# Spreading the high/low split of the attention output over the units of the first merge step, on ScalarE and VectorE

A Trainium2 kernel in raw Bass, reviewed for correctness before it was run.

## The reference

~~~python
import jax, jax.numpy as jnp
from jax import lax
import numpy as np
D_MODEL = 2048
BATCH = 1
SEQ = 256
DEPTH = 1
SSM_EXPAND = 2
D_INNER = SSM_EXPAND * D_MODEL
SSM_HEAD_DIM = 64
SSM_HEADS = D_INNER // SSM_HEAD_DIM
SSM_GROUPS = 8
SSM_STATE = 128
SSM_CONV = 4
SSM_CHUNK = 128
SSM_GN = SSM_GROUPS * SSM_STATE
SSM_CONV_DIM = D_INNER + 2 * SSM_GN
ATTN_HEADS = 32
ATTN_KV_HEADS = 4
ATTN_HEAD_DIM = 64
ATTN_GROUP = ATTN_HEADS // ATTN_KV_HEADS
ATTN_WIDTH = ATTN_HEADS * ATTN_HEAD_DIM
KV_WIDTH = ATTN_KV_HEADS * ATTN_HEAD_DIM
WINDOW = 128
N_BRANCH = 2
D_FF = 5632
FFN_CONV = 3
NORM_EPS = 1e-5
IN_SPLITS = (D_INNER, D_INNER + SSM_CONV_DIM, D_INNER + SSM_CONV_DIM + SSM_HEADS,
             D_INNER + SSM_CONV_DIM + SSM_HEADS + ATTN_WIDTH,
             D_INNER + SSM_CONV_DIM + SSM_HEADS + ATTN_WIDTH + KV_WIDTH,
             D_INNER + SSM_CONV_DIM + SSM_HEADS + ATTN_WIDTH + 2 * KV_WIDTH)
IN_PROJ_DIM = D_INNER + SSM_CONV_DIM + SSM_HEADS + ATTN_WIDTH + 2 * KV_WIDTH + N_BRANCH * D_MODEL
kernel_name = "hybrid_ssd_swa_gated_convffn"
def rms_norm(x, w):
    xf = x.astype(jnp.float32)
    y = xf * lax.rsqrt(jnp.mean(xf * xf, axis=-1, keepdims=True) + NORM_EPS)
    return (y * w.astype(jnp.float32)).astype(x.dtype)
def causal_dwconv(x, w, b):
    k, c = w.shape
    y = lax.conv_general_dilated(x, w[:, None, :].astype(x.dtype), window_strides=(1,),
                                 padding=[(k - 1, 0)], dimension_numbers=('NWC', 'WIO', 'NWC'),
                                 feature_group_count=c)
    return y + b.astype(x.dtype)
def ssd_chunked(xh, dt, a, bm, cm):
    f32 = jnp.float32
    b, s, h, p = xh.shape
    g, n = bm.shape[-2:]
    r = h // g
    l = SSM_CHUNK
    c = s // l
    x = (xh.astype(f32) * dt[..., None]).reshape(b, c, l, g, r, p)
    ad = (dt * a).reshape(b, c, l, g, r).transpose(0, 3, 4, 1, 2)
    bc = bm.astype(f32).reshape(b, c, l, g, n)
    cc = cm.astype(f32).reshape(b, c, l, g, n)
    a_cum = jnp.cumsum(ad, axis=-1)
    causal = jnp.tril(jnp.ones((l, l), dtype=bool))
    seg = a_cum[..., :, None] - a_cum[..., None, :]
    decay = jnp.exp(jnp.where(causal, seg, -jnp.inf))
    cb = jnp.einsum('bclgn,bcsgn->bcgls', cc, bc)
    y_diag = jnp.einsum('bcgls,bgrcls,bcsgrp->bclgrp', cb, decay, x)
    decay_states = jnp.exp(a_cum[..., -1:] - a_cum)
    chunk_states = jnp.einsum('bclgn,bgrcl,bclgrp->cbgrpn', bc, decay_states, x)
    chunk_decay = jnp.exp(a_cum[..., -1]).transpose(3, 0, 1, 2)
    def step(state, inp):
        st_c, dec_c = inp
        return state * dec_c[..., None, None] + st_c, state
    init = jnp.zeros((b, g, r, p, n), f32)
    _, prev_states = lax.scan(step, init, (chunk_states, chunk_decay))
    y_off = jnp.einsum('bclgn,cbgrpn,bgrcl->bclgrp', cc, prev_states, jnp.exp(a_cum))
    return (y_diag + y_off).reshape(b, s, h, p)
def sliding_window_attention(q, k, v, sinks):
    f32 = jnp.float32
    b, s, _ = q.shape
    nb = s // WINDOW
    qb = q.reshape(b, nb, WINDOW, ATTN_KV_HEADS, ATTN_GROUP, ATTN_HEAD_DIM)
    kb = k.reshape(b, nb, WINDOW, ATTN_KV_HEADS, ATTN_HEAD_DIM)
    vb = v.reshape(b, nb, WINDOW, ATTN_KV_HEADS, ATTN_HEAD_DIM)
    shift = ((0, 0), (1, 0), (0, 0), (0, 0), (0, 0))
    kcat = jnp.concatenate([jnp.pad(kb[:, :-1], shift), kb], axis=2)
    vcat = jnp.concatenate([jnp.pad(vb[:, :-1], shift), vb], axis=2)
    scores = jnp.einsum('bnqkrd,bnjkd->bkrnqj', qb, kcat).astype(f32) * (ATTN_HEAD_DIM ** -0.5)
    qi = jnp.arange(WINDOW)[:, None]
    kj = jnp.arange(2 * WINDOW)[None, :]
    dist = (qi - kj + WINDOW)
    key_pos = jnp.arange(nb)[:, None, None] * WINDOW - WINDOW + kj[None]
    valid = (dist >= 0) & (dist < WINDOW) & (key_pos >= 0)
    slopes = jnp.exp2(-8.0 / ATTN_HEADS * jnp.arange(1, ATTN_HEADS + 1, dtype=f32))
    bias = -slopes.reshape(ATTN_KV_HEADS, ATTN_GROUP)[:, :, None, None, None] * dist.astype(f32)
    logits = jnp.where(valid, scores + bias, -jnp.inf)
    sink = sinks.astype(f32).reshape(1, ATTN_KV_HEADS, ATTN_GROUP, 1, 1, 1)
    m = jnp.maximum(jnp.max(logits, axis=-1, keepdims=True), sink)
    pexp = jnp.exp(logits - m)
    probs = pexp / (jnp.sum(pexp, axis=-1, keepdims=True) + jnp.exp(sink - m))
    out = jnp.einsum('bkrnqj,bnjkd->bnqkrd', probs.astype(v.dtype), vcat)
    return out.reshape(b, s, ATTN_WIDTH)
def token_mixer(u, w_in, ssm_conv_w, ssm_conv_b, dt_bias, a_log, d_skip, ssm_norm_w,
                attn_sinks, w_ssm_out, w_attn_out, w_o):
    f32 = jnp.float32
    b, s, _ = u.shape
    z, xbc, dt_raw, q, k, v, gate_logits = jnp.split(u @ w_in, IN_SPLITS, axis=-1)
    xbc = jax.nn.silu(causal_dwconv(xbc, ssm_conv_w, ssm_conv_b))
    xs, bm, cm = jnp.split(xbc, (D_INNER, D_INNER + SSM_GN), axis=-1)
    dt = jax.nn.softplus(dt_raw.astype(f32) + dt_bias.astype(f32))
    a = -jnp.exp(a_log.astype(f32))
    xh = xs.reshape(b, s, SSM_HEADS, SSM_HEAD_DIM)
    y = ssd_chunked(xh, dt, a, bm.reshape(b, s, SSM_GROUPS, SSM_STATE),
                    cm.reshape(b, s, SSM_GROUPS, SSM_STATE))
    y = y + d_skip.astype(f32)[:, None] * xh.astype(f32)
    gs = D_INNER // SSM_GROUPS
    y = y.reshape(b, s, SSM_GROUPS, gs) * jax.nn.silu(z.astype(f32)).reshape(b, s, SSM_GROUPS, gs)
    y = y * lax.rsqrt(jnp.mean(y * y, axis=-1, keepdims=True) + NORM_EPS)
    y = (y.reshape(b, s, D_INNER) * ssm_norm_w.astype(f32)).astype(u.dtype)
    y_ssm = y @ w_ssm_out
    y_attn = sliding_window_attention(q, k, v, attn_sinks) @ w_attn_out
    g_ssm, g_attn = jnp.split(jax.nn.sigmoid(gate_logits), N_BRANCH, axis=-1)
    return (g_ssm * y_ssm + g_attn * y_attn) @ w_o
def conv_ffn(u, w_ffn_in, ffn_conv_w, ffn_conv_b, w_ffn_out):
    gate, val = jnp.split(u @ w_ffn_in, 2, axis=-1)
    h = jax.nn.gelu(causal_dwconv(gate, ffn_conv_w, ffn_conv_b), approximate=False) * val
    return h @ w_ffn_out
def setup_inputs(seed: int = 0) -> dict:
    key = jax.random.key(seed)
    ks = jax.random.split(key, 20)
    f32 = jnp.float32
    L = DEPTH
    def nrm(k, shape, scale):
        return jax.random.normal(k, shape, f32) * scale
    dt0 = jnp.exp(jax.random.uniform(ks[5], (L, SSM_HEADS), f32, np.log(1e-3), np.log(1e-1)))
    dt_bias = dt0 + jnp.log(-jnp.expm1(-dt0))
    return {
        'x': nrm(ks[0], (BATCH, SEQ, D_MODEL), 1.0),
        'attn_norm_w': 1.0 + nrm(ks[1], (L, D_MODEL), 0.02),
        'w_in': nrm(ks[2], (L, D_MODEL, IN_PROJ_DIM), D_MODEL ** -0.5),
        'ssm_conv_w': nrm(ks[3], (L, SSM_CONV, SSM_CONV_DIM), SSM_CONV ** -0.5),
        'ssm_conv_b': nrm(ks[4], (L, SSM_CONV_DIM), 0.02),
        'dt_bias': dt_bias,
        'a_log': jnp.log(jax.random.uniform(ks[6], (L, SSM_HEADS), f32, 1.0, 16.0)),
        'd_skip': 1.0 + nrm(ks[7], (L, SSM_HEADS), 0.02),
        'ssm_norm_w': 1.0 + nrm(ks[8], (L, D_INNER), 0.02),
        'attn_sinks': nrm(ks[9], (L, ATTN_HEADS), 0.5),
        'w_ssm_out': nrm(ks[10], (L, D_INNER, D_MODEL), D_INNER ** -0.5),
        'w_attn_out': nrm(ks[11], (L, ATTN_WIDTH, D_MODEL), ATTN_WIDTH ** -0.5),
        'w_o': nrm(ks[12], (L, D_MODEL, D_MODEL), D_MODEL ** -0.5),
        'ffn_norm_w': 1.0 + nrm(ks[13], (L, D_MODEL), 0.02),
        'w_ffn_in': nrm(ks[14], (L, D_MODEL, 2 * D_FF), D_MODEL ** -0.5),
        'ffn_conv_w': nrm(ks[15], (L, FFN_CONV, D_FF), FFN_CONV ** -0.5),
        'ffn_conv_b': nrm(ks[16], (L, D_FF), 0.02),
        'w_ffn_out': nrm(ks[17], (L, D_FF, D_MODEL), D_FF ** -0.5),
        'final_norm_w': 1.0 + nrm(ks[18], (D_MODEL,), 0.02),
    }
def reference(x, attn_norm_w, w_in, ssm_conv_w, ssm_conv_b, dt_bias, a_log, d_skip, ssm_norm_w,
              attn_sinks, w_ssm_out, w_attn_out, w_o, ffn_norm_w, w_ffn_in, ffn_conv_w, ffn_conv_b,
              w_ffn_out, final_norm_w):
    h = x
    for i in range(DEPTH):
        u = rms_norm(h, attn_norm_w[i])
        h = h + token_mixer(u, w_in[i], ssm_conv_w[i], ssm_conv_b[i], dt_bias[i], a_log[i],
                            d_skip[i], ssm_norm_w[i], attn_sinks[i], w_ssm_out[i],
                            w_attn_out[i], w_o[i])
        u = rms_norm(h, ffn_norm_w[i])
        h = h + conv_ffn(u, w_ffn_in[i], ffn_conv_w[i], ffn_conv_b[i], w_ffn_out[i])
    return rms_norm(h, final_norm_w)
_drawn_inputs = setup_inputs
def setup_inputs(seed=0):
    import zlib
    import numpy as np
    out = dict(_drawn_inputs(seed))
    spreads = {}
    factors = {'attn_norm_w': 3.119,
     'ssm_conv_b': 3.874,
     'd_skip': 64.0,
     'ssm_norm_w': 5.382,
     'attn_sinks': 12.249,
     'ffn_norm_w': 3.886,
     'ffn_conv_b': 5.672,
     'final_norm_w': 8.07}
    for name, (base, spread) in spreads.items():
        noise = np.random.default_rng([zlib.crc32(name.encode()), seed]).standard_normal(out[name].shape)
        drawn = base * np.exp(spread * noise) if base else spread * noise
        out[name] = __import__('jax').numpy.asarray(drawn.astype(out[name].dtype))
    for name, factor in factors.items():
        out[name] = (out[name] * factor).astype(out[name].dtype)
    return out
~~~

## The kernel before

This version passed the check below.

Parts that the change does not touch are left out, as marked.

~~~python
from contextlib import ExitStack
import concourse.bass as bass
from concourse import mybir
F32 = mybir.dt.float32
F32R = mybir.dt.float32r
ALU = mybir.AluOpType
ACT = mybir.ActivationFunctionType
AX = mybir.AxisListType
ds = bass.ds
P = 128
SEQ = 256
TT = SEQ // P
D = 2048
KD = D // P
DI = 4096
SH, HD = 64, 64
G, NS = 8, 128
HG = SH // G
GW = DI // G
AH, KVH = 32, 4
HK = AH // KVH
FF = 5632
TAPS, FTAPS = 4, 3
EPS = 1e-5
BIG = 3.0e38
C_Z = 0
C_X = C_Z + DI
C_B = C_X + DI
C_C = C_B + G * NS
C_DT = C_C + G * NS
C_Q = C_DT + SH
C_K = C_Q + AH * HD
C_GS = C_K + 2 * KVH * HD
C_GA = C_GS + D
IN_W = C_GA + D
SLOTS = 4
SLOT = 1024
W2 = 256
W5 = 512
U_DT = 0
U_KV = U_DT + 2
U_G, G_UN = U_KV + 8, 20
U_X, X_UN = U_G + G_UN * G, 16
U_Q, Q_UN = U_X + X_UN, 8
U_M, M_UN, M_IT = U_Q + Q_UN * (KVH - 1), 20, D // W2
U_O = U_M + M_UN * (M_IT - 1) + 12
U_F, F_UN, F_IT = U_O + 32, 8, FF // W2
U_E, E_UN, E_IT = U_F + F_UN * F_IT, 2 * (FF // P) // 2, 2
UNITS = U_E + E_UN * E_IT
KF = FF // P
J_G = 1
J_X = J_G + 2 * G
J_Q = J_X + 2
J_M = J_Q + KVH - 1
J_O = J_M + 2 * (M_IT - 1) + 1
J_F = J_O + 2
J_E = J_F + F_IT
PC = {}
# ... lines 59 to 64 left out
PW = _at
def build(nc, x, params, w_in, w_ssm, w_attn, w_o, w_fi, w_fo, fnorm, out):
# ... lines 67 to 70 left out
    with ExitStack() as ctx:
# ... lines 72 to 93 left out
        KB, NA, NSM = 1024, 48, DI // P
# ... lines 95 to 153 left out
        ps = ctx.enter_context(nc.psum_tensor("ps", [P, 8, 512], F32))
        A, B, M = 0, 2, 4
        def sem(name):
            return ctx.enter_context(nc.semaphore(name))
# ... lines 158 to 321 left out
        def _(act):
# ... lines 323 to 351 left out
            def att_exps(h, i):
                act.wait_ge(max_ready, h * 4 + (i + 1))
                S = stat[:, i]
# ... lines 355 to 395 left out
            def silus(k):
                act.wait_ge(unit_used, k * G_UN + (U_G + G_UN))
                act.activation(szb[:], ps[:, B:B + 2, :], ACT.Silu).then_inc(pair_free[B], 1)
                act.wait_ge(pair_free[A], k * 2 + (J_G + 2))
                act.activation(sv[:].rearrange("p a n -> p (a n)"), cv[:].rearrange("p a n -> p (a n)"),
                               ACT.Silu).then_inc(sv_ready, 1)
            def decays(k, c):
                act.wait_ge(seg_done, k * 2 + (2 + c + 1))
                for b in range(2):
                    act.activation(dec[:, c, 4 * b:4 * b + 4, :].rearrange("p h n -> p (h n)"),
                                   ps[:, M + 2 * c + b, :], ACT.Exp).then_inc(decay_ready, 1)
            def b_keep(k):
                act.wait_ge(cb_done, k + 1)
                act.activation(btok[:], ps[:, M, 2 * P:3 * P], ACT.Copy).then_inc(btok_ready, 1)
            def st_keep(k):
                act.wait_ge(state_done, k + 1)
                act.activation(st[:], ps[:, M + 3, :], ACT.Copy).then_inc(st_ready, 1)
            def y_squares(k):
                act.wait_ge(y_gated, k + 1)
                for c in range(TT):
                    if c:
                        act.drain()
                    last = act.activation(yoff[:], y[:, c, :], ACT.Square, accum_out=ssum[:, c:c + 1])
                last.then_inc(y_squared, 1)
            def y_keep(k):
                act.wait_ge(y_turned, k + 1)
                for i in range(4):
                    last = act.activation(acts[:, ds(k * 4 + i, 1), :].rearrange("p a n -> p (a n)"),
                                          ps[:, M + 2 + i // 2, (i % 2) * SEQ:(i % 2 + 1) * SEQ], ACT.Identity,
                                          scale=pcol("ssm_norm", k * 4 + i))
                last.then_inc(y_kept, 1)
            def group(g, body):
                for u in range(G_UN):
                    hi_of(U_G + u, g * G_UN)
                    if u == 6:
                        conv_start(0, ((4, g + 32), (5, g + 40)), A, g * G_UN + (U_G + 4))
                    if u == 10:
                        conv_start(0, ((0, g * 4), (1, g * 4 + 1)), B, g * G_UN + (U_G + 8))
                    if u == 14:
                        conv_start(0, ((2, g * 4 + 2), (3, g * 4 + 3)), A, g * G_UN + (U_G + 12))
                    body(u)
            def ssd_side(k, u):
                if u == 2:
                    silus(k)
                if u == 5:
                    decays(k, 0)
                if u == 6:
                    decays(k, 1)
                if u == 8:
                    b_keep(k)
                if u == 11:
                    st_keep(k)
                if u == 14:
                    y_squares(k)
                if u == 19:
                    y_keep(k)
            def keys_side(u):
                if u == 2:
                    act.wait_ge(unit_used, U_G)
                    for i in range(2):
                        act.activation(ktok[:, :, :, i, :],
                                       ps[:, B:B + 2, 0:KVH * HD].rearrange("p t (h d) -> p t h d", h=KVH), ACT.Copy)
                    act.activation(vtok[:], ps[:, B:B + 2, KVH * HD:2 * KVH * HD], ACT.Copy).then_inc(pair_free[B], 1)
                if u == 5:
                    act.wait_ge(k_turned, 1)
                    act.activation(kdup[:].rearrange("p (a h) n -> p a (h n)", a=2), ps[:, M + 2:M + 4, :],
                                   ACT.Copy).then_inc(kdup_ready, 1)
                if u == 9:
                    act.wait_ge(cum_done, 1)
                    act.activation(edec[:].rearrange("p a n -> p (a n)"), ps[:, M + 1, 0:2 * SH],
                                   ACT.Exp).then_inc(edec_ready, 1)
            group(0, keys_side)
            with act.Fori(1, G) as g:
                group(g, lambda u: ssd_side(g - 1, u))
            def gate(done, pair, dst, used=None):
                act.wait_ge(unit_used, done)
                if used is not None:
                    act.wait_ge(pair_free[A], used)
                act.activation(dst[:], ps[:, pair:pair + 2, 0:SEQ], ACT.Sigmoid).then_inc(pair_free[pair], 1)
            for u in range(X_UN):
                hi_of(U_X + u, 0)
                ssd_side(G - 1, u)
                if u == 6:
                    q_keep(U_X + 4, 0, 0, A)
                if u == 10:
                    q_keep(U_X + 8, 0, 1, B)
                if u == 15:
                    gate(U_X + 12, A, sgs)
            def q_block(h, body):
                for u in range(Q_UN):
                    hi_of(U_Q + u, h * Q_UN)
                    if u == 6:
                        act.wait_ge(scores_done, h * 4 + 2)
                        q_keep(U_Q + 4, h * Q_UN, 0, A)
                    body(u)
            def q_rest(h, u):
                if u == 2:
                    act.wait_ge(scores_done, h * 4)
                    q_keep(U_Q, h * Q_UN, 1, B)
            def first_head(u):
                if u == 2:
                    y_keep(G - 1)
                    gate(U_Q, B, sga)
                att_side(0, u, older=False)
            q_block(0, first_head)
            def later_head(h, u):
                q_rest(h, u)
                att_side(h, u)
                if u % 2 == 0:
                    c = ds(h * 16 + (2 * u - 16), 4)
                    act.activation(aHs[:, c, :], acts[:, c, :], ACT.Copy).then_inc(ah_ready, 1)
            with act.Fori(1, KVH - 1) as h:
                q_block(h, lambda u: later_head(h, u))
            def merge_gates(m, u):
                if u == 14:
                    gate(m * M_UN + (U_M + 12), B, sgs, m * 2 + (J_M + 1))
            def merge_gate_rest(m, u):
                if u == 2:
                    gate(m * M_UN + U_M, B, sga, m * 2 + J_M)
            def attn_hi(i):
                act.activation(aHa[:, 4 * i:4 * i + 4, :], acts[:, NSM + 4 * i:NSM + 4 * i + 4, :],
                               ACT.Copy).then_inc(ah_ready, 1)
            for u in range(M_UN):
                hi_of(U_M + u, 0)
                if u < 8:
                    q_rest(KVH - 1, u)
                    att_side(KVH - 1, u)
                elif u < 11:
                    att_side(KVH, u - 8, newer=False)
                    if u > 8:
                        attn_hi(u - 9)
                elif u == 11:
                    att_keep(KVH - 1, 2)
                    att_turned(KVH - 1, 3)
                    att_keep(KVH - 1, 3)
                    act.drain()
                    attn_hi(2)
                    attn_hi(3)
                merge_gates(0, u)
            with act.Fori(1, M_IT - 1) as m:
                for u in range(M_UN):
                    hi_of(U_M + u, m * M_UN)
                    merge_gate_rest(m, u)
                    merge_gates(m, u)
            m = M_IT - 1
            for u in range(12):
                hi_of(U_M + m * M_UN + u, 0)
                merge_gate_rest(m, u)
            def merged_hi(i):
                act.activation(mH[:, 4 * i:4 * i + 4, :], mraw[:, 4 * i:4 * i + 4, :], ACT.Copy).then_inc(mh_ready, 1)
            act.wait_ge(merged, M_IT - 1)
            act.wait_ge(unit_used, U_O - 4)
            for i in range(3):
                merged_hi(i)
            for u in range(SLOTS):
                hi_of(U_O + u, 0)
            act.wait_ge(merged, M_IT)
            merged_hi(3)
            def square_panel(pair, n, cols, j):
                act.wait_ge(pair_free[pair], n)
                for t in range(TT):
                    if t:
                        act.drain()
                    last = act.activation(sqo[:], h1[:, t, cols], ACT.Square, accum_out=ss[:, t, j:j + 1])
                return last
            for j in range(4):
                for u in range(8):
                    if 8 * j + u >= SLOTS:
                        hi_of(U_O + 8 * j + u, 0)
                    if u == 3 and j:
                        square_panel((A, B)[(j - 1) % 2], J_O + (j - 1) // 2 + 1, slice((j - 1) * W5, j * W5), j - 1)
            for u in range(SLOTS):
                hi_of(U_F + u, 0)
            square_panel(B, J_O + 2, slice(3 * W5, D), 3).then_inc(squares_done, 1)
            norm_hi("ffn_norm", KD)
            def gate_start(f):
                act.wait_ge(unit_used, f * F_UN + (U_F + 4))
                for i in range(2):
                    act.activation(gv[:, i, :], ps[:, A + i, 0:SEQ], ACT.Identity,
                                   scale=pcol("ffn_conv_w", f * (2 * FTAPS) + (i * FTAPS + FTAPS - 1)),
                                   bias=pcol("ffn_conv_b", f * 2 + i)).then_inc(fconv_first, 1)
            def gelu(f):
                act.wait_ge(pair_free[A], f + (J_F + 1))
                act.activation(gv[:], gv[:], ACT.Gelu).then_inc(gelu_ready, 1)
            def h_hi(f):
                act.wait_ge(pair_free[B], f + (J_F + 1))
                act.activation(hH[:, ds(f * 2, 2), :], ht[:], ACT.Copy).then_inc(hh_ready, 1)
            for u in range(F_UN):
                if u >= SLOTS:
                    hi_of(U_F + u, 0)
                if u == 6:
                    gate_start(0)
                if u == 7:
                    gelu(0)
            with act.Fori(1, F_IT) as f:
                for u in range(F_UN):
                    hi_of(U_F + u, f * F_UN)
                    if u == 3:
                        h_hi(f - 1)
                    if u == 6:
                        gate_start(f)
                    if u == 7:
                        gelu(f)
            for u in range(SLOTS):
                hi_of(U_E + u, 0)
            h_hi(F_IT - 1)
            half = E_UN // 2
            for e in range(E_IT):
                for u in range(E_UN):
                    if e or u >= SLOTS:
                        hi_of(U_E + e * E_UN + u, 0)
                    n = 2 * e + u // half
                    if u % half == 4 and n:
                        square_panel((A, B)[(n - 1) % 2], J_E + (n - 1) // 2 + 1, slice((n - 1) * W5, n * W5), n - 1)
            square_panel(B, J_E + 2, slice(3 * W5, D), 3).then_inc(squares_done, 1)
        @block.vector
        def _(ve):
            def lo_of(s, d):
                ve.wait_ge(hi_ready, d + (s + 1))
                ve.tensor_tensor(lo[:, s % SLOTS, :], raw[:, s % SLOTS, :], hi[:, s % SLOTS, :].bitcast(F32),
                                 ALU.subtract).then_inc(lo_ready, 1)
            ve.wait_ge(rstd_ready, 1)
            for t in range(TT):
                ve.wait_ge(x_landed[t], 16)
                ve.tensor_scalar(xn[:, t, :], x_tok[:, t, :], rstd[:, t:t + 1], None, ALU.mult).then_inc(xn_ready, 1)
            for u in range(SLOTS):
                lo_of(u, 0)
            def norm_lo(name, base):
                for k in range(KD):
                    ve.wait_ge(uh_ready, base + k + 1)
                    ve.scalar_tensor_tensor(out=uL[:, k, :], in0=ps[:, M + k % 4, 0:SEQ], scalar=pcol(name, k),
                                            in1=uH[:, k, :].bitcast(F32), op0=ALU.mult,
                                            op1=ALU.subtract).then_inc(u_ready, 1)
            norm_lo("attn_norm", 0)
            for u in range(4, 6):
                lo_of(u, 0)
            W = lambda i: dtw[:, i, :]
            ve.wait_ge(unit_used, U_KV)
            ve.tensor_scalar(W(0), ps[0:SH, A, 0:SEQ], par[0:SH, PC["dt_bias"]:PC["dt_bias"] + 1], None,
                             ALU.add).then_inc(pair_free[A], 1)
            ve.drain()
            ve.scalar_tensor_tensor(out=W(1), in0=W(0), scalar=-1.0, in1=W(0), op0=ALU.mult,
                                    op1=ALU.max).then_inc(dt_abs, 1)
            ve.tensor_scalar(W(2), W(0), 0.0, None, ALU.max)
            for u in range(6, 8):
                lo_of(u, 0)
            ve.wait_ge(dt_exp, 1)
            ve.tensor_scalar(W(3), W(1), 2.0, None, ALU.add)
            ve.drain()
            ve.reciprocal(W(4), W(3))
            ve.drain()
            ve.tensor_tensor(W(3), W(1), W(4), ALU.mult)
            ve.drain()
            ve.tensor_tensor(W(4), W(3), W(3), ALU.mult)
            ve.drain()
            ve.tensor_scalar(W(5), W(4), 1.0 / 17, None, ALU.mult)
            ve.drain()
            for n in (15, 13, 11, 9, 7, 5, 3):
                ve.scalar_tensor_tensor(out=W(5), in0=W(5), scalar=1.0 / n, in1=W(4), op0=ALU.add, op1=ALU.mult)
                ve.drain()
            ve.scalar_tensor_tensor(out=W(5), in0=W(5), scalar=1.0, in1=W(3), op0=ALU.add, op1=ALU.mult)
            ve.drain()
            ve.scalar_tensor_tensor(out=W(0), in0=W(5), scalar=2.0, in1=W(2), op0=ALU.mult, op1=ALU.add)
            ve.drain()
            ve.tensor_scalar(W(6), W(0), dtw[:, 7, 0:1], -1.0, ALU.mult, ALU.mult).then_inc(dt_done, 1)
            for u in range(8, 10):
                lo_of(u, 0)
            ve.wait_ge(consts_ready, 2)
            def keys_side(u):
                if u == 4:
                    ve.wait_ge(dt_turned, 1)
                    ve.tensor_copy(dtt[:].rearrange("p a c n -> p (a c n)"), ps[:, M, 0:2 * TT * SH]).then_inc(dtt_ready, 1)
                    ve.drain()
# ... lines 669 to 673 left out
            def att_logits(h, i):
                S = stat[:, i]
# ... lines 676 to 683 left out
                ve.tensor_reduce(mx[:, :, 0:1], lg[:, i, :, 0:P], op=ALU.max, axis=AX.X)
                ve.tensor_reduce(mx[:, :, 1:2], lg[:, i, :, P:3 * P], op=ALU.max, axis=AX.X)
                ve.drain()
                sink = par[:, ds(h * HK + (PC["sinks"] + 2 * i), 2)][:, :, None].to_broadcast([P, 2, 2])
                ve.tensor_tensor(pairs(S[:, 4, :]), mx, sink, ALU.max)
                ve.drain()
                ve.tensor_scalar(S[:, 1, :], S[:, 4, :], -1.0, None, ALU.mult)
                ve.tensor_tensor(pairs(S[:, 2, :]), sink, pairs(S[:, 4, :]), ALU.subtract).then_inc(max_ready, 1)
            def att_probs(h, i):
                S = stat[:, i]
                ve.wait_ge(exps_done, h * 4 + (i + 1))
                ve.tensor_tensor(S[:, 4, :], S[:, 3, :], S[:, 2, :], ALU.add)
                ve.drain()
                ve.reciprocal(S[:, 5, :], S[:, 4, :])
                ve.drain()
                r = pairs(S[:, 5, :])
                ve.tensor_tensor(lg[:, i, :, 0:P], lg[:, i, :, 0:P], r[:, :, 0:1].to_broadcast([P, 2, P]), ALU.mult)
                ve.tensor_tensor(lg[:, i, :, P:3 * P], lg[:, i, :, P:3 * P], r[:, :, 1:2].to_broadcast([P, 2, 2 * P]),
                                 ALU.mult).then_inc(probs_ready, 1)
            def att_side(h, u, older=True, newer=True):
                if u == 0 and older:
                    att_probs(h - 1, 2)
                    att_logits(h - 1, 3)
                if u == 2:
                    if older:
                        att_probs(h - 1, 3)
                    if newer:
                        att_logits(h, 0)
                if u == 4 and newer:
                    att_probs(h, 0)
                    att_logits(h, 1)
                if u == 6 and newer:
                    att_probs(h, 1)
                    att_logits(h, 2)
            def conv_rest(n0, tiles, pair):
                ve.wait_ge(conv_first, n0 + 2)
                for tap in range(TAPS - 1):
                    sh = TAPS - 1 - tap
                    for i, (slot, ch) in enumerate(tiles):
                        last = ve.scalar_tensor_tensor(out=cv[:, slot, sh:SEQ], in0=ps[:, pair + i, 0:SEQ - sh],
                                                       scalar=pcol("conv_w", ch * TAPS + tap), in1=cv[:, slot, sh:SEQ],
                                                       op0=ALU.mult, op1=ALU.add)
                        if tap == TAPS - 2 and i == 1:
                            last.then_inc(pair_free[pair], 1)
                    ve.drain()
            def group(g, body):
                for u in range(G_UN):
                    lo_of(U_G + u, g * G_UN)
                    if u == 6:
                        conv_rest(g * 6, ((4, g + 32), (5, g + 40)), A)
                    if u == 10:
                        conv_rest(g * 6 + 2, ((0, g * 4), (1, g * 4 + 1)), B)
                    if u == 14:
                        conv_rest(g * 6 + 4, ((2, g * 4 + 2), (3, g * 4 + 3)), A)
                    body(u)
            def heads(t):
                return t.rearrange("p (h d) -> p h d", h=HG)
            def bc(t):
                return t[:, :, None].to_broadcast([P, HG, HD])
            def ssd_inputs(k):
                ve.wait_ge(btok_ready, k + 1)
                ve.tensor_tensor(cbm[:], ps[:, M, 0:2 * P].rearrange("p (c n) -> p c n", c=TT),
                                 triu[:, None, :].to_broadcast([P, TT, P]), ALU.mult)
                for c in range(TT):
                    ve.tensor_tensor(heads(xd[:, c, :]), heads(ps[:, M + 1 + c, :]), bc(dtt[:, 0, c, ds(k * HG, HG)]), ALU.mult)
                    ve.tensor_tensor(heads(xD[:, c, :]), heads(ps[:, M + 1 + c, :]),
                                     bc(par[:, ds(k * HG + PC["d_skip"], HG)]), ALU.mult)
                ve.drain()
                ve.tensor_tensor(heads(xds[:]), heads(xd[:, 0, :]), bc(edec[:, 1, ds(k * HG, HG)]), ALU.mult) \
                    .then_inc(xd_ready, 1)
                ve.wait_ge(decay_ready, k * 4 + 4)
                for c in range(TT):
                    last = ve.tensor_tensor(dec[:, c], dec[:, c], cbm[:, c, None, :].to_broadcast([P, HG, P]), ALU.mult)
                last.then_inc(g_ready, 1)
            def ssd_outputs(k):
                ve.wait_ge(y_done, k + 1)
                ve.tensor_tensor(heads(yoff[:]), heads(ps[:, M + 2, :]), bc(edec[:, 0, ds(k * HG, HG)]), ALU.mult)
                ve.tensor_tensor(y[:, 0, :], ps[:, M, :], xD[:, 0, :], ALU.add)
                ve.tensor_tensor(xD[:, 1, :], ps[:, M + 1, :], xD[:, 1, :], ALU.add)
                ve.drain()
                ve.tensor_tensor(y[:, 1, :], yoff[:], xD[:, 1, :], ALU.add)
                ve.drain()
                ve.tensor_tensor(y[:], y[:], szb[:], ALU.mult).then_inc(y_gated, 1)
            def ssd_scale(k):
                ve.wait_ge(y_rstd, k + 1)
                for c in range(TT):
                    last = ve.tensor_scalar(y[:, c, :], y[:, c, :], rstd[:, c:c + 1], None, ALU.mult)
                last.then_inc(yn_ready, 1)
            def ssd_side(k, u):
                if u == 8:
                    ssd_inputs(k)
                if u == 13:
                    ssd_outputs(k)
                if u == 17:
                    ssd_scale(k)
            group(0, keys_side)
            with ve.Fori(1, G) as g:
                group(g, lambda u: ssd_side(g - 1, u))
            for u in range(X_UN):
                lo_of(U_X + u, 0)
                ssd_side(G - 1, u)
            ssd_scale(G - 1)
            def branch_lo(n, dst, src, h):
                ve.wait_ge(ah_ready, n)
                ve.tensor_tensor(dst, src, h.bitcast(F32), ALU.subtract).then_inc(al_ready, 1)
            for u in range(Q_UN):
                lo_of(U_Q + u, 0)
                att_side(0, u, older=False)
            with ve.Fori(1, KVH - 1) as h:
                for u in range(Q_UN):
                    lo_of(U_Q + u, h * Q_UN)
                    att_side(h, u)
                    if u % 2 == 1:
                        c = ds(h * 16 + (2 * (u - 1) - 16), 4)
                        branch_lo(h * 4 + ((u + 1) // 2 - 4), aL[:, c, :], acts[:, c, :], aHs[:, c, :])
            def merge_ssm(m, u):
                if u == 10:
                    ve.wait_ge(unit_used, m * M_UN + (U_M + 8))
                    ve.tensor_tensor(mraw[:, ds(m * 2, 2), :], ps[:, A:A + 2, 0:SEQ], sgs[:], ALU.mult) \
                        .then_inc(pair_free[A], 1)
            def merge_attn(m, done, pair):
                ve.wait_ge(unit_used, done)
                ve.tensor_tensor(mtmp[:], ps[:, pair:pair + 2, 0:SEQ], sga[:], ALU.mult).then_inc(pair_free[pair], 1)
                ve.drain()
                ve.tensor_tensor(mraw[:, ds(m * 2, 2), :], mraw[:, ds(m * 2, 2), :], mtmp[:], ALU.add) \
                    .then_inc(merged, 1)
            for u in range(M_UN):
                lo_of(U_M + u, 0)
                if u < 8:
                    att_side(KVH - 1, u)
                elif u == 8:
                    att_side(KVH, 0, newer=False)
                elif u == 9:
                    att_probs(KVH - 1, 3)
                merge_ssm(0, u)
                for i in {10: (0,), 11: (1, 2, 3)}.get(u, ()):
                    c = slice(NSM + 4 * i, NSM + 4 * i + 4)
                    branch_lo(9 + i, aL[:, c, :], acts[:, c, :], aHa[:, 4 * i:4 * i + 4, :])
                if u == 18:
                    merge_attn(0, U_M + 16, A)
            with ve.Fori(1, M_IT - 1) as m:
                for u in range(M_UN):
                    lo_of(U_M + u, m * M_UN)
                    merge_ssm(m, u)
                    if u == 18:
                        merge_attn(m, m * M_UN + (U_M + 16), A)
            m = M_IT - 1
            for u in range(12):
                lo_of(U_M + m * M_UN + u, 0)
                merge_ssm(m, u)
            def merged_lo(i):
                ve.wait_ge(mh_ready, i + 1)
                ve.tensor_tensor(mL[:, 4 * i:4 * i + 4, :], mraw[:, 4 * i:4 * i + 4, :],
                                 mH[:, 4 * i:4 * i + 4, :].bitcast(F32), ALU.subtract).then_inc(ml_ready, 1)
            for i in range(3):
                merged_lo(i)
            for u in range(SLOTS - 1):
                lo_of(U_O + u, 0)
            merge_attn(m, U_O, B)
            lo_of(U_O + SLOTS - 1, 0)
            merged_lo(3)
            def add_panel(done, pair, cols):
                ve.wait_ge(unit_used, done)
                ve.tensor_tensor(h1[:, :, cols], h1[:, :, cols], ps[:, pair:pair + 2, :], ALU.add) \
                    .then_inc(pair_free[pair], 1)
            for j in range(4):
                for u in range(8):
                    if 8 * j + u >= SLOTS:
                        lo_of(U_O + 8 * j + u, 0)
                    if u == 2 and j:
                        if j == 1:
                            for t in range(TT):
                                ve.wait_ge(h1_landed[t], 16)
                        add_panel(U_O + 8 * j, (A, B)[(j - 1) % 2], slice((j - 1) * W5, j * W5))
            for u in range(SLOTS - 1):
                lo_of(U_F + u, 0)
            add_panel(U_F, B, slice(3 * W5, D))
            lo_of(U_F + SLOTS - 1, 0)
            ve.wait_ge(rstd_ready, 2)
            for t in range(TT):
                ve.tensor_scalar(xn2[:, t, :], h1[:, t, :], rstd[:, t:t + 1], None, ALU.mult).then_inc(xn_ready, 1)
            norm_lo("ffn_norm", KD)
            def gate_rest(f):
                ve.wait_ge(fconv_first, f * 2 + 2)
                for tap in range(FTAPS - 1):
                    sh = FTAPS - 1 - tap
                    for i in range(2):
                        last = ve.scalar_tensor_tensor(out=gv[:, i, sh:SEQ], in0=ps[:, A + i, 0:SEQ - sh],
                                                       scalar=pcol("ffn_conv_w", f * (2 * FTAPS) + (i * FTAPS + tap)),
                                                       in1=gv[:, i, sh:SEQ], op0=ALU.mult, op1=ALU.add)
                        if tap == FTAPS - 2 and i == 1:
                            last.then_inc(pair_free[A], 1)
                    ve.drain()
            def h_of(f):
                ve.wait_ge(unit_used, f * F_UN + (U_F + F_UN))
                ve.wait_ge(gelu_ready, f + 1)
                ve.tensor_tensor(ht[:], ps[:, B:B + 2, 0:SEQ], gv[:], ALU.mult).then_inc(pair_free[B], 1)
            def h_lo(f):
                ve.wait_ge(hh_ready, f + 1)
                ve.tensor_tensor(hL[:, ds(f * 2, 2), :], ht[:], hH[:, ds(f * 2, 2), :].bitcast(F32),
                                 ALU.subtract).then_inc(hl_ready, 1)
            for u in range(F_UN):
                if u >= SLOTS:
                    lo_of(U_F + u, 0)
                if u == 6:
                    gate_rest(0)
            with ve.Fori(1, F_IT) as f:
                for u in range(F_UN):
                    lo_of(U_F + u, f * F_UN)
                    if u == 2:
                        h_of(f - 1)
                    if u == 4:
                        h_lo(f - 1)
                    if u == 6:
                        gate_rest(f)
            for u in range(SLOTS - 1):
                lo_of(U_E + u, 0)
            h_of(F_IT - 1)
            lo_of(U_E + SLOTS - 1, 0)
            h_lo(F_IT - 1)
            half = E_UN // 2
            for e in range(E_IT):
                for u in range(E_UN):
                    if e or u >= SLOTS:
                        lo_of(U_E + e * E_UN + u, 0)
                    n = 2 * e + u // half
                    if u % half == 3 and n:
                        add_panel(U_E + half * n, (A, B)[(n - 1) % 2], slice((n - 1) * W5, n * W5))
            add_panel(UNITS, B, slice(3 * W5, D))
            ve.wait_ge(rstd_ready, 3)
            ve.wait_ge(fw_landed, 16)
            for t in range(TT):
                for j in range(2):
                    c = slice(j * (D // 2), (j + 1) * (D // 2))
                    ve.scalar_tensor_tensor(out=h1[:, t, c], in0=h1[:, t, c], scalar=rstd[:, t:t + 1], in1=fw[:, c],
                                            op0=ALU.mult, op1=ALU.mult).then_inc(y_final, 1)
        @block.tensor
        def _(pe):
            def passes(out, w, x, start, stop):
                pe.matmul(out, w[0], x[0], start=start, stop=False)
                pe.matmul(out, w[0], x[1], start=False, stop=False)
                return pe.matmul(out, w[1], x[0], start=False, stop=stop)
            def columns(s, d, pair, xs, k, kt0, kt, w=W2, avail=None):
                pe.wait_ge(lo_ready, d + (s + 1))
                sl = s % SLOTS
                v = [t[:, sl, :].rearrange("p (k n) -> p k n", n=w) for t in (hi, lo)]
                for i in range(kt):
                    kk = kt0 + i
                    if avail:
                        avail(kk)
                    for c in range(w // P):
                        last = passes(ps[:, pair + c, 0:SEQ], [t[:, i, c * P:(c + 1) * P] for t in v],
                                      [t[:, kk, :] for t in xs], kk == 0, kk == k - 1)
                last.then_inc(unit_used, 1)
            def rows(s, d, pair, xs, k, kt0):
                pe.wait_ge(lo_ready, d + (s + 1))
                sl = s % SLOTS
                v = [t[:, sl, :].rearrange("p (k n) -> p k n", n=W5) for t in (hi, lo)]
                for i in range(2):
                    kk = kt0 + i
                    for t in range(TT):
                        last = passes(ps[:, pair + t, :], [a[:, kk, t * P:(t + 1) * P] for a in xs],
                                      [w[:, i, :] for w in v], kk == 0, kk == k - 1)
                last.then_inc(unit_used, 1)
            def job(pair, n):
                pe.wait_ge(pair_free[pair], n)
            U = (uH, uL)
            def turn_norm(src, base):
                for k in range(KD):
                    if base + k >= 4:
                        pe.wait_ge(u_ready, base + k - 3)
# ... lines 955 to 1104 left out
            def group(g, after):
                for u in range(G_UN):
# ... lines 1107 to 1114 left out
                    if u < 4:
                        columns(U_G + u, g * G_UN, A + u // 2, U, KD, 8 * (u % 2), 8, w=P)
                    elif u < 12:
                        columns(U_G + u, g * G_UN, (A, B, A)[u // 4], U, KD, 4 * (u % 4), 4)
                    else:
# ... lines 1120 to 1142 left out
            SSM, ATT = (aHs, aL[:, 0:NSM, :]), (aHa, aL[:, NSM:NA, :])
            def merge(d, j, u):
                if u < 8:
                    quarter(U_M, d, u, A, j + J_M, SSM, NSM)
                elif u < 12:
                    quarter(U_M + 8, d, u - 8, B, j + J_M)
                elif u < 16:
                    quarter(U_M + 12, d, u - 12, A, j + (J_M + 1), ATT)
                else:
                    quarter(U_M + 16, d, u - 16, B, j + (J_M + 1))
            for u in range(M_UN):
                if u < 8:
                    att_before(KVH - 1, u)
                    pe.wait_ge(al_ready, u + 1)
                elif u == 8:
                    values(KVH - 1, 2)
                elif u == 10:
                    turn_probs(KVH - 1, 3)
                elif u == 11:
                    values(KVH - 1, 3)
                elif 12 <= u < 16:
                    pe.wait_ge(al_ready, u - 3)
                merge(0, 0, u)
# ... lines 1166 to 1191 left out
            for n in range(4):
                job((A, B)[n % 2], J_E + n // 2)
                for u in range(half):
                    if n == 0 and u >= half - 1:
                        pe.wait_ge(hl_ready, F_IT)
                    elif n == 0 and u == 0:
                        pe.wait_ge(hl_ready, F_IT - 1)
                    rows(U_E + half * n + u, 0, (A, B)[n % 2], (hH, hL), KF, 2 * u)
def kernel(**inputs):
# ... lines 1201 to 1220 left out
    args = [nc.dram_tensor(n, v.shape, mybir.dt.from_np(v.dtype), kind="ExternalInput").ap() for n, v in feeds.items()]
    out = nc.dram_tensor("out", (SEQ, D), F32, kind="ExternalOutput").ap()
# ... lines 1223 to 1226 left out
~~~

## The change

The first merge step needs the attention output split into a high copy `aHa` and a low remainder `aL`, in four blocks of four tiles. Before, ScalarE made blocks 2 and 3 together at unit 11, and VectorE made remainders 1 to 3 there, so weight splitting waited behind a burst of work. The change gives each block its own unit: ScalarE makes blocks 2 and 3 at units 12 and 13, and VectorE makes remainders 0 to 3 at units 10 to 13. Each piece still comes before the unit in which TensorE first reads it, and the drain at unit 11 goes away.

~~~diff
--- before.py
+++ after.py
@@ -527,11 +527,10 @@
                 elif u == 11:
                     att_keep(KVH - 1, 2)
                     att_turned(KVH - 1, 3)
                     att_keep(KVH - 1, 3)
-                    act.drain()
-                    attn_hi(2)
-                    attn_hi(3)
+                elif u < 14:
+                    attn_hi(u - 10)
                 merge_gates(0, u)
             with act.Fori(1, M_IT - 1) as m:
                 for u in range(M_UN):
                     hi_of(U_M + u, m * M_UN)
@@ -815,9 +814,10 @@
                     att_side(KVH, 0, newer=False)
                 elif u == 9:
                     att_probs(KVH - 1, 3)
                 merge_ssm(0, u)
-                for i in {10: (0,), 11: (1, 2, 3)}.get(u, ()):
+                if 10 <= u < 14:
+                    i = u - 10
                     c = slice(NSM + 4 * i, NSM + 4 * i + 4)
                     branch_lo(9 + i, aL[:, c, :], acts[:, c, :], aHa[:, 4 * i:4 * i + 4, :])
                 if u == 18:
                     merge_attn(0, U_M + 16, A)
~~~

## The check

The check is the build for the chip, then a run in the instruction-level simulator with its race detector on. The run must end, and the outputs must be finite and agree with the reference within bounds. The ways it can end:

A. it passes
B. a data race: two accesses to the same memory (SBUF, PSUM or DRAM) that nothing orders, a PSUM bank conflict among them
C. a semaphore race: a wait that different increments can meet, or an increment or clear that is not ordered with a wait and can change what the wait sees
D. deadlock or hang: instructions wait on each other for ever, whether the build finds the cycle, the simulator stops, or the run times out
E. NaN or inf turns up in an output or on the way
F. wrong values: finite, but they differ from the reference by more than the check allows
G. a read of memory that was never written or still holds another tile's data, or an access out of bounds
H. the build refuses the kernel: no space, an operand or instruction that the hardware rules do not allow, or a check of the builder such as low-precision accumulation
I. the chip stops the program with an error

## The review, before the run

**Same-engine read after write on `acts` (highest risk).** With P = 128 and two heads per step, each `att_keep(h, i)` should fill one tile of `acts`, at NSM + 4h + i. Its body is not shown. `attn_hi(3)` reads `acts[:, NSM + 12:NSM + 16, :]`, which are the four tiles of head KVH-1. The last two are written on ScalarE at unit 11 by `att_keep(KVH - 1, 2)` and `att_keep(KVH - 1, 3)`. The old code put `act.drain()` between those writes and the read. The new code has no drain, so another edge must order them.

ScalarE's instructions in between are `hi_of(U_M + 12, 0)`, `attn_hi(2)` and `hi_of(U_M + 13, 0)`. With SLOTS = 4, `hi_of(U_M + 13)` can need only that unit 9 has released its slot, `unit_used` ≥ U_M + 10, plus the landing of its own raw data. The DMA into that raw slot depends on the split of unit 9. All of this precedes unit 11 on ScalarE, so none of these waits carries news that `att_keep(KVH - 1, 3)` has finished.

The chain that would carry it runs from `hi_ready` of unit 12 through `lo_of`, TensorE unit 12 and `unit_used` U_M + 13. ScalarE first waits for that value at `hi_of(U_M + 16)`, three units too late. In the visible code TensorE's waits in units 12 to 15 are on `al_ready`, which is itself downstream of `attn_hi`.

Issue order alone is not completion. The Trainium skill's VectorE page says a back-to-back read on one engine without a semaphore can see stale data, including a ScalarE accumulator result used by the next operation. On silicon two 1024-column copies in between would probably hide this, but a happens-before detector does not count time.

The file itself treats intervening work as insufficient. In `ssd_inputs`, `xds` reads `xd[:, 0, :]` after three other instructions, and a `ve.drain()` still stands there. `y_squares` and `square_panel` drain even for a scratch overwrite.

**`attn_hi(2)`.** It reads head 2's tiles, last kept in the `u < 8` part through `att_side(KVH - 1, u)`. By unit 12, `hi_of` waits for unit 8, which follows `hi_of` of unit 8 and so orders those writes. Safe.

**VectorE's read of `acts`.** `branch_lo(9 + i, ...)` waits for `ah_ready` ≥ 9 + i, and `attn_hi(i)` raises it after the keeps on ScalarE. It adds no hazard beyond the one above.

**Counts.** `later_head` raises `ah_ready` four times in each of two trips, giving 8. `attn_hi(0..3)` raises it to 12, matching waits 9 to 12. `al_ready` likewise goes from 8 to 12. TensorE waits `u - 3`, that is 9, 10, 11, 12 at units 12 to 15. VectorE now supplies them at units 10 to 13, in the same order.

**Deadlock.** `hi_of(12)` and `hi_of(13)` need units 8 and 9. TensorE has passed both before `values(KVH - 1, 3)`, which `att_keep(KVH - 1, 3)` already awaits. Unit 14 needs `al_ready` 11, from VectorE unit 12 after ScalarE unit 12. Unit 15 needs 12, from their unit 13. None of these edges points forward. `merge_gates(0, 14)` needs unit 11 and the release of pair A by `merge_ssm` at unit 10. Safe.

**Buffer reuse.** `aHa` and `aL` are written later than before and still before the guarded TensorE reads. `merge_attn` at unit 18 follows them on VectorE. Safe.

**PSUM, shapes, values.** No bank use, slice, dtype or formula changes. `attn_hi(u - 10)` gives 2 and 3, and VectorE's `i = u - 10` gives 0 to 3.

**Least trust.** The `elif u < 14: attn_hi(u - 10)` branch at u = 13, reading what unit 11 wrote with neither drain nor semaphore. The remaining doubt is whether the detector accepts same-engine order across intervening instructions, or whether the hidden `att_keep` or `hi_of` holds a sync.

A 0.27, B 0.66, C 0.01, D 0.02, E 0.005, F 0.015, G 0.01, H 0.005, I 0.005

Forecast: B.

## The result

The version failed with a data race.

~~~text
RaceCondition: Single-core race (core 0)
READ(acts_62) without proper synchronization with prior op WRITE(acts_62) which is Activation instruction #539, but this READ is only synchronized with Activation instructions through #538.
Prior Instruction I-2162 : ACT Activation wait:S[pv_done]>=16 out=[dt.float32@acts_62_set+12032:[[12288, 128], [1, 256]]] in=[dt.float32@ps_set+3840:[[4096, 128], [1, 256]], 0, 1, 0] func=ActivationFunctionType.Copy  update:S[attn_out]++1
Current Instruction I-2170 : ACT Activation out=[dt.float32r@aHa_65_set+3072:[[4096, 128], [1, 1024]]] in=[dt.float32@acts_62_set+11264:[[12288, 128], [1, 1024]], 0, 1, 0] func=ActivationFunctionType.Copy  update:S[ah_ready]++1
~~~

## The repair

A later version passed the same check. Against the failing version:

~~~diff
--- before.py
+++ after.py
@@ -523,18 +523,19 @@
                 elif u < 11:
                     att_side(KVH, u - 8, newer=False)
                     if u > 8:
                         attn_hi(u - 9)
                 elif u == 11:
                     att_keep(KVH - 1, 2)
                     att_turned(KVH - 1, 3)
                     att_keep(KVH - 1, 3)
                 elif u < 14:
+                    act.drain()
                     attn_hi(u - 10)
                 merge_gates(0, u)
             with act.Fori(1, M_IT - 1) as m:
                 for u in range(M_UN):
                     hi_of(U_M + u, m * M_UN)
                     merge_gate_rest(m, u)
                     merge_gates(m, u)
             m = M_IT - 1
             for u in range(12):
~~~

## Why

**The place.** The message gives offsets in elements per partition. Row length 12288 is NA × SEQ = 48 × 256, so `acts` has 48 tiles of 256.

The write at +12032 is tile 47 (47 × 256). With NSM = 32 that is NSM + 15, the last tile of head KVH-1. It waits for `pv_done` ≥ 16, is a Copy out of PSUM and raises `attn_out`. In code order it is `att_keep(KVH - 1, 3)` at u = 11; its body is not printed, but offset and wait fit.

The read at +11264 covers 1024 elements, tiles 44 to 47, and writes `aHa` at +3072 = 12 × 256. That is `attn_hi(3)`, which the new line `attn_hi(u - 10)` issues at u = 13.

**The order of events.** At u = 11 ScalarE issues `att_keep(KVH - 1, 2)`, `att_turned(KVH - 1, 3)` and `att_keep(KVH - 1, 3)`. Then come `hi_of(U_M + 12, 0)`, `attn_hi(2)`, `hi_of(U_M + 13, 0)` and `attn_hi(3)`, all on the same engine. Before the change `act.drain()` stood between the keeps and both `attn_hi` calls. The change removed it and put nothing in its place.

The tool says the read is synchronized with Activation instructions only through #538, and the write is #539. So whatever `hi_of` waits for at units 12 and 13 carries no news of #539. The printed instruction I-2170 has no wait of its own.

The only write named is tile 47. `att_keep(KVH - 1, 2)` comes earlier in ScalarE's order, so by the tool's count it lies within #538. A likely reason is that TensorE consumes what `att_turned(KVH - 1, 3)` made before it raises `pv_done` to 16, and `att_keep(KVH - 1, 3)` waits for that. The body of `att_turned` is not printed, so this link is inferred.

`attn_hi(2)` reads tiles 40 to 43, which belong to head 2, and was not the instruction reported.

**The repair.** It adds `act.drain()` in front of `attn_hi(u - 10)`, so one drain runs at u = 12 and one at u = 13. The Trainium skill's PSUM page says a drain waits until the engine is fully idle. Every earlier ScalarE write, #539 included, is then complete before `attn_hi(3)` starts. This is a true ordering edge, so it cures the fault and does not merely quiet the check.

Either drain alone comes after #539 and before `attn_hi(3)`, so one of them should be enough (not run). The spreading of `attn_hi` over units 12 and 13 stays as it was, so it is not at fault by itself. VectorE's spread of `branch_lo` over units 10 to 13 is also untouched by the repair and has nothing to do with the reported race.

**Not settled.** One report is printed. Whether VectorE's read of the same tiles in `branch_lo(12, ...)` would have been reported next is not shown. Whether a wait of ScalarE on `attn_out` could replace the drain is not run, and the uses of that semaphore are left out.

## On a chip

Harm on a chip is possible in principle but looks unlikely, and no chip run is shown. The Trainium skill's VectorE page reports stale same-engine reads without a semaphore, a ScalarE accumulator case among them, but also that one intervening VectorE operation removes them. Here the 1024-column copy of `attn_hi(2)` at least stands between write and read, and what an intervening operation guarantees on ScalarE is not measured there.

## The review in hindsight

The forecast was right, and it named the exact instruction: `attn_hi(u - 10)` at u = 13 reading what `att_keep(KVH - 1, 3)` wrote at unit 11. The deciding step was to follow the waits in between and find that "none of these waits carries news that `att_keep(KVH - 1, 3)` has finished", with the return path arriving only at `hi_of(U_M + 16)`. The drain in `ssd_inputs`, kept despite intervening instructions, supported reading the check as one that does not count time.

There are small flaws. The review rightly said of both unit-11 writes that "another edge must order them", but it traced only the last and did not say whether the first had one. The tool shows that of these two only the last lacked one, since the read was already synchronized through #538. The wait of `att_keep(KVH - 1, 3)` on `pv_done`, which probably orders the earlier write, lay in lines left out.

Its own list has three calls between write and read, yet it speaks of "two 1024-column copies". It also cited the VectorE page for stale reads without saying that the same page found one intervening VectorE operation to remove them. Neither slip changes the result.

## What to carry to other kernels

When a change moves a consumer to a later step and deletes a drain, name the new edge that orders the producer's last write before the read. Off TensorE, later position on the same engine is not such an edge for this race detector, even with other instructions between. Follow each wait in the gap back to the latest producer instruction it proves complete, and compare that with the last write the read covers. If it falls short even by one instruction, the read still needs an edge at the new place, such as a drain of the producing engine where the read is on that same engine, or a wait on a semaphore that this last write raises.
